# A change to a kernel

A Trainium2 kernel in raw Bass. Each change is traced through the code before it is run; then its result is given, and at the end why.

## The inputs

From the reference program:

~~~python
D_MODEL = 1024
BATCH = 1
SEQ = 256
DEPTH = 2
ROPE_THETA = 10000.0
MLA_HEADS = 8
MLA_NOPE_DIM = 64
MLA_ROPE_DIM = 32
MLA_V_DIM = 64
MLA_Q_RANK = 768
MLA_KV_RANK = 256
Q_BLOCK = 128
NSA_HEADS = 8
NSA_GROUPS = 2
NSA_HEADS_PER_GROUP = NSA_HEADS // NSA_GROUPS
NSA_HEAD_DIM = 64
CMP_BLOCK = 32
CMP_STRIDE = 16
CMP_HIDDEN = 2 * NSA_HEAD_DIM
SEL_BLOCK = 64
SEL_TOPN = 16
WINDOW = 512
NSA_Q_CHUNK = 64
FORCE_SCORE = 1e9
PEER_HEADS = 8
PEER_KEY_DIM = 128
PEER_N_KEYS = 128
PEER_N_EXPERTS = PEER_N_KEYS * PEER_N_KEYS
PEER_TOPK = 16
PEER_TOKEN_CHUNK = 128
DEEPNORM_ALPHA = (2 * DEPTH) ** 0.25
DEEPNORM_BETA = (8 * DEPTH) ** -0.25
LN_EPS = 1e-5
RMS_EPS = 1e-6
NEG_BIG = -1e30
MLA_MIX = MLA_HEADS * MLA_V_DIM
NSA_MIX = NSA_HEADS * NSA_HEAD_DIM
IN_WIDTHS = (MLA_Q_RANK, MLA_KV_RANK, MLA_ROPE_DIM, NSA_MIX,
             6 * NSA_GROUPS * NSA_HEAD_DIM, 3 * NSA_HEADS, 2 * D_MODEL)
IN_WIDTH = sum(IN_WIDTHS)
kernel_name = "hybrid_mla_nsa_peer_deepnorm"
~~~

The reference program's inputs, by name, type and shape:

~~~text
x: float32 [1, 256, 1024]
positions: int32 [1, 256]
ln_in_g: float32 [1024]
ln_in_b: float32 [1024]
w_in: float32 [2, 1024, 4408]
mla_q_norm: float32 [2, 768]
mla_w_uq: float32 [2, 768, 768]
mla_kv_norm: float32 [2, 256]
mla_w_ukv: float32 [2, 256, 1024]
nsa_cmp_k_pe: float32 [2, 32, 64]
nsa_cmp_k_w1: float32 [2, 2048, 128]
nsa_cmp_k_w2: float32 [2, 128, 64]
nsa_cmp_v_pe: float32 [2, 32, 64]
nsa_cmp_v_w1: float32 [2, 2048, 128]
nsa_cmp_v_w2: float32 [2, 128, 64]
w_branch_mla: float32 [2, 512, 1024]
w_branch_nsa: float32 [2, 512, 1024]
w_out: float32 [2, 1024, 1024]
ln1_g: float32 [2, 1024]
ln1_b: float32 [2, 1024]
peer_w_query: float32 [2, 1024, 1024]
peer_sub_keys: float32 [2, 8, 2, 128, 64]
peer_u: float32 [2, 16384, 1024]
peer_v: float32 [2, 16384, 1024]
ln2_g: float32 [2, 1024]
ln2_b: float32 [2, 1024]
~~~

## The kernel

This version passes the check below. Parts that the changes do not touch are left out, as marked.

~~~python
from contextlib import ExitStack
import numpy as np
import concourse.bass as bass
from concourse import mybir
F32 = mybir.dt.float32
F32R = mybir.dt.float32r
I32 = mybir.dt.int32
U32 = mybir.dt.uint32
BF16 = mybir.dt.bfloat16
ALU = mybir.AluOpType
ACT = mybir.ActivationFunctionType
AX = mybir.AxisListType
P = 128
SEQ, D, DEPTH = 256, 1024, 2
TT = SEQ // P
DK = D // P
HEADS = 8
NOPE, ROPE, VDIM = 64, 32, 64
QKD = NOPE + ROPE
Q_RANK, KV_RANK = 768, 256
HD = 64
GROUPS = 2
CMP_BLOCK, CMP_STRIDE = 32, 16
NCMP = (SEQ - CMP_BLOCK) // CMP_STRIDE + 1
NKEYS, TOPK = 128, 16
ALPHA = (2 * DEPTH) ** 0.25
LN_EPS, RMS_EPS, NEG = 1e-5, 1e-6, -1e30
MLA_SCALE, NSA_SCALE = QKD ** -0.5, HD ** -0.5
LOWEST = -3.0e38
TWO_PI = 2 * np.pi
PI_A = 6.28125
PI_B = np.round((TWO_PI - PI_A) * 2.0 ** 20) / 2.0 ** 20
PI_C = float(np.float32(TWO_PI - PI_A - PI_B))
ROUND = 12582912.0
C_KR = Q_RANK + KV_RANK
C_NQ = C_KR + ROPE
C_KV = C_NQ + HEADS * HD
C_NG = C_KV + 6 * GROUPS * HD
C_MG = C_NG + 3 * HEADS
GW = GROUPS * HD
COLS_A = [(C_NQ, 512), (C_KV, GW), (C_KV + 2 * GW, GW), (C_KV + 4 * GW, GW), (C_KV + 5 * GW, GW)]
ROT = HEADS + 3 * GROUPS
COLS_B = [(C_KV + GW, GW), (C_KV + 3 * GW, GW), (C_KR, ROPE), (C_NG, 3 * HEADS)]
WB = 2 * GW + ROPE + 3 * HEADS
SLOTS = 4
N_LAT, N_UQ, N_UKV, N_B, N_A, N_MG, N_BR, N_OUT, N_PQ = 8, 6, 2, 4, 8, 16, 8, 8, 8
MG_EARLY = 2
T_LAT = 0
T_UQ = T_LAT + N_LAT
T_B = T_UQ + N_UQ
T_UKV = T_B + N_B
T_MG = T_UKV + N_UKV
T_A = T_MG + MG_EARLY
T_MG2 = T_A + N_A
T_BR = T_MG2 + N_MG - MG_EARLY
MG_TILE = [T_MG + c for c in range(MG_EARLY)] + [T_MG2 + c for c in range(N_MG - MG_EARLY)]
T_OUT = T_BR + N_BR
T_PQ = T_OUT + N_OUT
FRONT = T_PQ + N_PQ
T_U = FRONT
T_V = T_U + NKEYS
NT = T_V + NKEYS
TURNS = NT // SLOTS
AHEAD = 3
assert NT % SLOTS == 0 and FRONT % SLOTS == 0
A_LAT, A_RMS, A_B, A_HID, A_KCVC, A_CS, A_ATT, A_BR, A_PQ, A_SCR, A_U, A_G = (
    0, 8, 10, 17, 19, 20, 24, 40, 48, 56, 64, 192)
ATT_ORDER = "F0 F1 O0 F2 O1 F3 O2 F4 F5 O3 F6 F7 O4 O5 O6 O7".split()
O_USE = [A_ATT + ATT_ORDER.index(f"O{k}") for k in range(8)]
MG_USE = [12, 13, 14, 15, 16, 18, 22, 23] + [A_ATT + ATT_ORDER.index(f"F{k}") for k in range(8)]
NACC = 256
R_RMS, R_HID, R_KCVC, R_CS, R_O, R_SCR, R_G = 0, 2, 3, 4, 6, 14, 22
NREADY = R_G + SEQ // 4
NG = SEQ // 4
HOTS = 4
X_XT, X_Q, X_K, X_NQ, X_KT, X_CD, X_PC, X_AT, X_XT2, X_PK = 0, 4, 8, 12, 16, 18, 20, 24, 42, 46
NTR = 48
W_UQ, W_UKV, W_A, W_OUT, W_V = range(5)
NWIDE = 5
R_LAT, R_LN1, R_LN2 = TT, TT + 1, 2 * TT + 1
OPEN = 1
UNITS = [("mla", 0), ("mla", 1), ("sel", 0), ("win", 0), ("sel", 1), ("win", 1)]
NU = len(UNITS) * TT
O_OF = [0, 1, 2, 2, 3, 3]
def unit(u):
    tt, i = divmod(u, len(UNITS))
    kind, hg = UNITS[i]
    tr = [X_AT + u] if tt == 0 else [X_AT + 6 + 2 * (u - 6), X_AT + 7 + 2 * (u - 6)]
    return kind, hg, tt, tt * 4 + O_OF[i], tr
class Steps:
    def __init__(self, eng, sem, base, per_pass, apart=None):
        self.eng, self.sem, self.base, self.per_pass, self.n = eng, sem, base, per_pass, 0
        self.apart = apart
    def link(self, ins):
        ins.then_inc(self.sem, 1)
        self.n += 1
        self.eng.wait_ge(self.sem, self.base + self.n)
        if self.apart is not None:
            self.eng.sem_inc(self.apart, 1)
    def mark(self, ins):
        ins.then_inc(self.sem, 1)
        self.n += 1
    def settle(self):
        self.eng.wait_ge(self.sem, self.base + self.n)
        if self.apart is not None:
            self.eng.sem_inc(self.apart, 1)
    def end(self):
        assert self.n == self.per_pass, (self.n, self.per_pass)
def build(nc, t, out):
    with ExitStack() as ctx:
        def sem(name):
            return ctx.enter_context(nc.semaphore(name))
        base = 16512
        def at(name, shape, dt, offset):
            return nc.alloc_sbuf_tensor_at(name, shape, dt, offset=base + offset)
        K = 1024
        big = at("big", [P, NKEYS, SEQ], F32, 0)
# ... lines 118 to 140 left out
        w1 = at("w1", [P, 2, 16, P], F32, 0)
        gates = at("gates", [P, 16, SEQ], F32, 88 * K)
        sq = at("sq", [P, 8, SEQ], F32, 104 * K)
        sc = at("sc", [P, 2, 4, SEQ], F32, 104 * K)
        pT = at("pT", [P, 2, 2, 512], F32, 112 * K)
        pcT = at("pcT", [16, HEADS, SEQ], F32, 120 * K)
        S0 = NKEYS - 16
        o = 128 * K
        xs = at("xs", [P, TT, D], F32, o)
        xT_hi = at("xT_hi", [P, DK, SEQ], F32R, o + 8 * K)
        xT_lo = at("xT_lo", [P, DK, SEQ], F32R, o + 16 * K)
        hot_i = at("hot_i", [P, HOTS, 4, P], F32, o + 8 * K)
        hot_j = at("hot_j", [P, HOTS, 4, P], F32, o + 16 * K)
        w_hi = at("w_hi", [P, SLOTS, SEQ], F32R, o + 16 * K)
        w_lo = at("w_lo", [P, SLOTS, SEQ], F32R, o + 20 * K)
        raw = at("raw", [P, SLOTS, 1024], F32, o + 24 * K)
        lo = at("lo", [P, SLOTS, 1024], F32R, o + 24 * K)
        hi = at("hi", [P, SLOTS, 1024], F32R, o + 40 * K)
        o += 56 * K
        where = [o]
        def small(name, shape, dt=F32):
            size = int(np.prod(shape[1:])) * (2 if dt == BF16 else 4)
            got = at(name, shape, dt, where[0])
            where[0] += (size + 31) // 32 * 32
            assert base + where[0] <= 229344
            return got
# ... lines 167 to 184 left out
        picksT = small("picksT", [P, 3, SEQ])
# ... lines 186 to 211 left out
        w2 = small("w2", [P, 2, HD])
        hid = small("hid", [P, 2, GROUPS * NCMP])
        kc = small("kc", [HD, GROUPS * NCMP])
        vc = small("vc", [16, GROUPS, HD])
        pos_i = small("pos_i", [P, TT], I32)
        pos_f = small("pos_f", [P, TT])
        freq = small("freq", [P, 48])
        ang = at("ang", [P, 4, TT, 48], F32, 0)
        warm = small("warm", [P, 2])
        acc = ctx.enter_context(nc.psum_tensor("acc", [P, 2, 512], F32))
        tr = ctx.enter_context(nc.psum_tensor("tr", [P, 2, 512], F32))
        wide = ctx.enter_context(nc.psum_tensor("wide", [P, TT, 1024], F32))
        loaded = [sem(f"loaded{s}") for s in range(SLOTS)]
        hi_done = sem("hi_done")
        lo_done = sem("lo_done")
        slot_free = [sem(f"slot_free{s}") for s in range(SLOTS)]
        acc_ready = sem("acc_ready")
        acc_read = [sem("acc_read0"), sem("acc_read1")]
        tr_ready = sem("tr_ready")
# ... lines 231 to 273 left out
        hot_i_odd = sem("hot_i_odd")
        hot_j_ready = sem("hot_j_ready")
        w_hi_done = sem("w_hi_done")
        w_lo_done = sem("w_lo_done")
        dve_step = sem("dve_step")
        route_step = sem("route_step")
        ln_step = sem("ln_step")
        pool_step = sem("pool_step")
        warm_step = sem("warm_step")
        stored = sem("stored")
        apart = sem("apart")
        block = ctx.enter_context(nc.Block())
        @block.sync
        def _(sp):
            for free in slot_free:
                sp.sem_inc(free, OPEN)
            sp.dma_start(pos_i[:], t["positions"]).then_inc(pos_loaded, 16)
            sp.dma_start(freq[:], t["freq"].partition_broadcast(P)).then_inc(pos_loaded, 16)
            for tt in range(TT):
                sp.dma_start(xs[:, tt], t["x"][:, tt]).then_inc(x_loaded[tt], 16)
            def load(l, src, first, turns):
                with sp.Fori(0, turns) as q:
                    for s in range(SLOTS):
                        turn = l * TURNS + (q + first // SLOTS)
                        sp.wait_ge(slot_free[s], OPEN + turn)
                        sp.dma_start(raw[:, s], src[l, q * SLOTS + s]).then_inc(loaded[s], 16)
            with sp.Fori(0, DEPTH) as l:
# ... lines 301 to 307 left out
        def _(pool):
            pst = Steps(pool, pool_step, 0, 10)
            def ln_load(i):
                for r in range(2):
                    pool.dma_start(ln_par[:, r], t["ln"][i, r].partition_broadcast(P)).then_inc(ln_loaded, 16)
# ... lines 313 to 327 left out
            def rsqrt(n, a, b):
                pool.wait_ge(var_ready, n + 1)
                nc.gpsimd.tensor_tensor(rstd[:, a:b], var[:, a:b], neg_half[:, a:b], ALU.pow).then_inc(rstd_ready, 1)
            for tt in range(TT):
                rsqrt(tt, tt, tt + 1)
            with pool.Fori(0, DEPTH) as l:
                pool.wait_ge(slot_free[SLOTS - 1], OPEN + l * TURNS)
                pool.dma_start(lat_g[:], t["lat_g"][l]).then_inc(small_loaded, 16)
                pool.dma_start(pe[:], t["cmp_pe"][l]).then_inc(small_loaded, 16)
                pool.dma_start(w2[:], t["cmp_w2"][l]).then_inc(small_loaded, 16)
                rsqrt(5 * l + R_LAT, 0, 2 * TT)
                pool.wait_ge(slot_free[(T_MG - 1) % SLOTS], OPEN + l * TURNS + (T_MG - 1) // SLOTS + 1)
                pool.dma_start(w1[:], t["cmp_w1"][l]).then_inc(w1_loaded, 16)
                pool.wait_ge(tr_ready, l * NTR + X_NQ)
# ... lines 342 to 353 left out
        def _(act):
            def split_hi(l, q, s):
                act.wait_ge(loaded[s], (l * TURNS + q + 1) * 16)
                nc.scalar.activation(hi[:, s], raw[:, s], ACT.Identity).then_inc(hi_done, 1)
            def tile_step(l, n):
                split_hi(l, (n + AHEAD) // SLOTS, (n + AHEAD) % SLOTS)
            def tile_used(l, q, s):
                act.wait_ge(slot_free[s], OPEN + l * TURNS + q + 1)
            def tr_copy(l, i, dst, src):
                act.wait_ge(tr_ready, l * NTR + i + 1)
                nc.scalar.activation(dst, src, ACT.Identity).then_inc(tr_read[i % 2], 1)
            def warm_up(func, n):
                nc.scalar.activation(warm[:, 1:2], warm[:, 0:1], func).then_inc(warm_step, 1)
                act.wait_ge(warm_step, n)
            act.wait_ge(consts_ready, 1)
            nc.scalar.activation(ident_r[:], ident[:], ACT.Identity).then_inc(masks_ready, 1)
# ... lines 370 to 373 left out
            with act.Fori(0, DEPTH) as l:
# ... lines 375 to 377 left out
                def transposed_hi(first, hi_first, dst):
                    for g in range(4):
                        act.wait_ge(tr_ready, l * NTR + first + g + 1)
                        nc.scalar.activation(dst(g), tr[:, (first + g) % 2].rearrange("p (c t) -> p c t", c=4),
                                             ACT.Identity).then_inc(tr_hi, 1)
                def xT_part(g):
                    tt, cg = divmod(g, 2)
                    return xT_hi[:, 4 * cg:4 * cg + 4, tt * P:(tt + 1) * P]
# ... lines 386 to 402 left out
                def gate_copy(c, split=True):
                    n, use = MG_TILE[c], MG_USE[c]
                    tile_used(l, n // SLOTS, n % SLOTS)
                    nc.scalar.activation(gates[:, c], acc[:, use % 2, :SEQ], ACT.Identity).then_inc(acc_read[use % 2], 1)
                    if split:
                        tile_step(l, n)
# ... lines 409 to 414 left out
                def heads_copy(i, part, width, bank, scale=1.0):
                    act.wait_ge(tr_ready, l * NTR + i + 1)
                    nc.scalar.activation(part, tr[:width, bank].rearrange("p (h t) -> p h t", h=4), ACT.Identity,
                                         scale=scale).then_inc(tr_read[bank], 1)
# ... lines 419 to 427 left out
                gate_copy(4)
                act.wait_ge(acc_ready, l * NREADY + R_HID + 1)
                nc.scalar.activation(hid[:], acc[:, A_HID % 2, :2 * GROUPS * NCMP].rearrange("p (c n) -> p c n", c=2),
                                     ACT.Gelu).then_inc(acc_read[A_HID % 2], 1)
                gate_copy(5)
                for tt in range(TT):
                    act.wait_ge(cmp_shifted, l * TT + tt + 1)
                    nc.scalar.activation(cs[:, tt, :, :NCMP], cs[:, tt, :, :NCMP], ACT.Exp).then_inc(cmp_exp, 1)
                gate_copy(6)
# ... lines 437 to 441 left out
                def copy_o(oi):
                    act.wait_ge(acc_ready, l * NREADY + R_O + oi + 1)
                    tt, i = divmod(oi, 4)
                    bank = O_USE[oi] % 2
                    nc.scalar.activation(oT_hi[:, i // 2, 2 * (i % 2):2 * (i % 2) + 2, tt * P:(tt + 1) * P],
                                         acc[:, bank, :256].rearrange("p (c t) -> p c t", c=2), ACT.Identity).then_inc(o_hi, 1)
                def copy_pT(u):
                    for kb, i in enumerate(unit(u)[4]):
                        if i % 2 == 0:
                            tr_copy(l, i, pT[:, u % 2, kb], tr[:, 0])
                def exp_scores(u):
                    tt = unit(u)[2]
                    if u >= 2:
                        act.wait_ge(tr_ready, l * NTR + unit(u - 2)[4][-1] + 1)
                    act.wait_ge(max_ready, l * NU + u + 1)
                    for h in range(4):
                        ins = nc.scalar.activation(sc[:, u % 2, h, :(tt + 1) * P],
                                                   wide[:, u % 2, 256 * h:256 * h + (tt + 1) * P],
                                                   ACT.Exp, bias=negmax[:, u % 2, h:h + 1],
                                                   accum_out=sums[:, u % 2, h:h + 1])
                    ins.then_inc(exp_ready, 1)
# ... lines 463 to 474 left out
                for b in range(2):
                    act.wait_ge(acc_read[b], OPEN + l * (NACC // 2) + A_BR // 2)
                g2 = gates[:].rearrange("p (b c) t -> p b c t", b=2)
                for q in range(4):
                    nc.scalar.activation(g2[:, :, 2 * q:2 * q + 2], g2[:, :, 2 * q:2 * q + 2],
                                         ACT.Sigmoid).then_inc(gates_ready, 1)
                for q in range(4):
                    for e in range(2):
                        tile_step(l, T_BR + 2 * q + e)
                    act.wait_ge(mix_sum, l * 4 + q + 1)
                    nc.scalar.activation(xT_hi[:, 2 * q:2 * q + 2], mix[:, q % 2, 0].rearrange("p (f t) -> p f t", f=2),
                                         ACT.Identity).then_inc(mix_hi, 1)
                for n in range(T_OUT, T_PQ):
                    tile_step(l, n)
                transposed_hi(X_XT2, 4, xT_part)
                warm_up(ACT.Gelu, l * 2 + 2)
                with act.Fori(0, N_PQ // SLOTS) as i:
                    for e in range(SLOTS):
                        tile_used(l, (i + (T_PQ + e) // SLOTS), (T_PQ + e) % SLOTS)
                        nc.scalar.activation(pqT[:, i * SLOTS + e], acc[:, e % 2, :SEQ],
                                             ACT.Identity).then_inc(acc_read[e % 2], 1)
                        split_hi(l, (i + (T_PQ + e + AHEAD) // SLOTS), (T_PQ + e + AHEAD) % SLOTS)
                for i in range(8):
                    c, p = divmod(i, 2)
                    act.wait_ge(acc_ready, l * NREADY + R_SCR + i + 1)
                    nc.scalar.activation(big[:, S0 + 4 * c:S0 + 4 * c + 4, p * P:(p + 1) * P],
                                         acc[:, p].rearrange("p (u n) -> p u n", u=4),
                                         ACT.Identity).then_inc(acc_read[p], 1)
                def gelu_tile(i, e):
                    n = T_U + e
                    tile_used(l, (i * 2 + n // SLOTS), n % SLOTS)
                    nc.scalar.activation(big[:, i * 8 + e], acc[:, e % 2, :SEQ], ACT.Gelu).then_inc(acc_read[e % 2], 1)
                def after_gelu(i, e):
                    n = T_U + e + AHEAD
                    split_hi(l, (i * 2 + n // SLOTS), n % SLOTS)
                with act.Fori(0, NKEYS // 8 - 1) as i:
                    for e in range(8):
                        gelu_tile(i, e)
                        after_gelu(i, e)
                for e in range(8):
                    gelu_tile(NKEYS // 8 - 1, e)
                    if e < 7:
                        after_gelu(NKEYS // 8 - 1, e)
                act.wait_ge(best_ready, l + 1)
                nc.scalar.activation(picks[:, 2], picks[:, 2], ACT.Exp).then_inc(gate_exp, 1)
                after_gelu(NKEYS // 8 - 1, 7)
                def distances(i, e):
                    act.wait_ge(acc_ready, l * NREADY + (R_G + 1 - HOTS) + (i * HOTS + e))
                    for r in range(4):
                        tok = i * (4 * HOTS) + (4 * e + r)
                        ins = nc.scalar.activation(hot_i[:, e % HOTS, r], iota[:], ACT.Abs,
                                                   bias=picksT[:, 0, bass.ds(tok, 1)], scale=-1.0)
                    ins.then_inc(distance_done, 1)
                def one_hot(i, e):
                    if e % 2 == 1:
                        return
                    act.wait_ge(distance_done, l * NG + (i * HOTS + (e + 1)))
                    nc.scalar.activation(hot_i[:, e], hot_i[:, e], ACT.Relu, bias=ones[:, 0:1],
                                         scale=-1.0).then_inc(hot_i_ready, 1)
                act.wait_ge(tr_read[X_PK % 2], OPEN + l * (NTR // 2) + NTR // 2)
                distances(0, 0)
                with act.Fori(0, NG // HOTS - 1) as i:
# ... lines 537 to 543 left out
                def split_w_hi(j, s):
                    nc.scalar.activation(w_hi[:, s], big[:, j], ACT.Identity).then_inc(w_hi_done, 1)
                for b in range(2):
                    act.wait_ge(acc_read[b], OPEN + l * (NACC // 2) + NACC // 2)
                for j in range(AHEAD):
                    split_w_hi(j, j)
# ... lines 550 to 557 left out
        def _(dve):
            def split_lo(l, q, s):
                dve.wait_ge(hi_done, l * NT + q * SLOTS + s + 1)
                nc.vector.tensor_tensor(lo[:, s], raw[:, s], hi[:, s].bitcast(F32), ALU.subtract).then_inc(lo_done, 1)
            def tile_step(l, n):
                split_lo(l, (n + AHEAD) // SLOTS, (n + AHEAD) % SLOTS)
            def tile_used(l, q, s):
                dve.wait_ge(slot_free[s], OPEN + l * TURNS + q + 1)
            def tr_copy(l, i, dst, src):
                dve.wait_ge(tr_ready, l * NTR + i + 1)
                nc.vector.tensor_copy(dst, src).then_inc(tr_read[i % 2], 1)
            def statistics(tt, chain):
                for c in range(2):
                    chain.link(nc.vector.bn_stats(stats[:, tt, c], xs[:, tt, 512 * c:512 * c + 512]))
                dve.sem_inc(apart, 1)
                chain.link(nc.vector.bn_aggr(mv[:, tt], stats[:, tt].rearrange("p c s -> p (c s)")))
            def normalise(tt, nth, loads, chain, meanwhile=None):
                nc.vector.tensor_scalar(var[:, tt:tt + 1], mv[:, tt, 1:2], LN_EPS, None, ALU.add).then_inc(var_ready, 1)
                dve.wait_ge(ln_loaded, loads)
                chain.link(nc.vector.scalar_tensor_tensor(out=xs[:, tt], in0=xs[:, tt], scalar=mv[:, tt, 0:1],
                                                          in1=ln_par[:, 0], op0=ALU.subtract, op1=ALU.mult))
                if meanwhile is not None:
                    meanwhile()
                dve.wait_ge(rstd_ready, nth + 1)
                nc.vector.scalar_tensor_tensor(out=xs[:, tt], in0=xs[:, tt], scalar=rstd[:, tt:tt + 1],
                                               in1=ln_par[:, 1], op0=ALU.mult, op1=ALU.add).then_inc(x_ready, 1)
            dve.sem_inc(mixed_ready, OPEN)
            tab = Steps(dve, tables_step, 0, 19)
# ... lines 586 to 597 left out
            tab.link(nc.vector.scalar_tensor_tensor(out=ang[:, 1], in0=ang[:, 0], scalar=-1.0, in1=ang[:, 0],
                                                    op0=ALU.mult, op1=ALU.max))
            nc.vector.tensor_scalar(ang[:, 1], ang[:, 1], -1.0, float(np.pi / 2), ALU.mult, ALU.add).then_inc(angles_ready, 1)
            chain = Steps(dve, ln_step, 0, TT * 4)
            for tt in range(TT):
# ... lines 603 to 621 left out
            with dve.Fori(0, DEPTH) as l:
                st = Steps(dve, dve_step, l * DVE_STEPS, DVE_STEPS)
                split_lo(l, 0, 0)
                def transposed_lo(first, hi_first, dst_hi, dst_lo):
                    for g in range(4):
                        dve.wait_ge(tr_hi, l * 8 + hi_first + g + 1)
                        nc.vector.tensor_tensor(dst_lo(g), tr[:, (first + g) % 2].rearrange("p (c t) -> p c t", c=4),
                                                dst_hi(g).bitcast(F32), ALU.subtract).then_inc(tr_read[(first + g) % 2], 1)
                def x_part(part):
                    def f(g):
                        tt, cg = divmod(g, 2)
                        return part[:, 4 * cg:4 * cg + 4, tt * P:(tt + 1) * P]
                    return f
                def rotate(dst, src, cos, sin, heads, width, tmp_a, tmp_b, release=None):
                    h = width // 2
                    a = tmp_a[:, :heads * width].rearrange("p (h d) -> p h d", d=width)
                    b = tmp_b[:, :heads * width].rearrange("p (h d) -> p h d", d=width)
                    full = [P, heads, width]
                    half = [P, heads, h]
                    st.link(nc.vector.tensor_tensor(a, src, cos.unsqueeze(1).broadcast_to(full), ALU.mult))
                    st.link(nc.vector.tensor_tensor(b[:, :, :h], src[:, :, h:], sin[:, :h].unsqueeze(1).broadcast_to(half), ALU.mult))
                    st.link(nc.vector.tensor_tensor(b[:, :, h:], src[:, :, :h], sin[:, h:].unsqueeze(1).broadcast_to(half), ALU.mult))
                    if release is not None:
                        release()
                    return nc.vector.tensor_tensor(dst, a, b, ALU.add)
# ... lines 647 to 707 left out
                    def release():
                        nc.vector.tensor_copy(v_win[:, tt], wide[:, tt, ROT * HD:]).then_inc(wide_read[tt], 1)
# ... lines 710 to 769 left out
                def largest(u):
                    keys_n = (unit(u)[2] + 1) * P
                    dve.wait_ge(wide_ready, l * NU + u + 1)
                    nc.vector.tensor_reduce(negmax[:, u % 2], wide[:, u % 2].rearrange("p (h k) -> p h k", h=4)[:, :, :keys_n],
                                            AX.X, ALU.max, negate=True).then_inc(max_ready, 1)
                def weights_out(u):
                    kind, hg, tt, oi, trs = unit(u)
                    dve.wait_ge(exp_ready, l * NU + u + 1)
                    st.link(nc.vector.reciprocal(recip[:, u % 2], sums[:, u % 2]))
                    if kind != "mla":
                        g = ngate[:, tt].rearrange("p (h b) -> p h b", b=3)[:, 4 * hg:4 * hg + 4, 1 if kind == "sel" else 2]
                        st.link(nc.vector.tensor_tensor(recip[:, u % 2], recip[:, u % 2], g, ALU.mult))
                    for h in range(4):
                        s = sc[:, u % 2, h, :(tt + 1) * P]
                        ins = nc.vector.tensor_scalar(s, s, recip[:, u % 2, h:h + 1], None, ALU.mult)
                    ins.then_inc(p_ready, 1)
                def copy_pT(u):
                    for kb, i in enumerate(unit(u)[4]):
                        if i % 2 == 1:
                            tr_copy(l, i, pT[:, u % 2, kb], tr[:, 1])
                def output_lo(oi):
                    tt, i = divmod(oi, 4)
                    bank = O_USE[oi] % 2
                    dve.wait_ge(o_hi, l * 8 + oi + 1)
                    part = (slice(None), i // 2, slice(2 * (i % 2), 2 * (i % 2) + 2), slice(tt * P, (tt + 1) * P))
                    nc.vector.tensor_tensor(oT_lo[part], acc[:, bank, :256].rearrange("p (c t) -> p c t", c=2),
                                            oT_hi[part].bitcast(F32), ALU.subtract).then_inc(acc_read[bank], 1)
# ... lines 797 to 809 left out
                def mixed_lo(q):
                    dve.wait_ge(mix_hi, l * 4 + q + 1)
                    nc.vector.tensor_tensor(xT_lo[:, 2 * q:2 * q + 2], mix[:, q % 2, 0].rearrange("p (f t) -> p f t", f=2),
                                            xT_hi[:, 2 * q:2 * q + 2].bitcast(F32), ALU.subtract).then_inc(mixed_ready, 1)
                for q in range(4):
                    for e in range(2):
# ... lines 816 to 826 left out
                    for e in range(2):
                        dve.wait_ge(acc_read[e], OPEN + l * (NACC // 2) + A_BR // 2 + q + 1)
                    nc.vector.tensor_tensor(mix[:, q % 2, 0], mix[:, q % 2, 0], mix[:, q % 2, 1], ALU.add).then_inc(mix_sum, 1)
                tile_step(l, T_OUT)
                mixed_lo(3)
                for n in range(T_OUT + 1, T_PQ - AHEAD):
                    tile_step(l, n)
                def add_and_norm(nth, last_tile, use, request, loads, meanwhile=None):
                    for tt in range(TT):
                        if tt == 0:
                            dve.wait_ge(half_ready, l * 2 + nth + 1)
                        else:
                            tile_used(l, last_tile // SLOTS, last_tile % SLOTS)
                        nc.vector.scalar_tensor_tensor(out=xs[:, tt], in0=xs[:, tt], scalar=ALPHA, in1=wide[:, tt],
                                                       op0=ALU.mult, op1=ALU.add).then_inc(wide_read[tt], 1)
                        dve.wait_ge(wide_read[tt], OPEN + l * NWIDE + use + 1)
                        statistics(tt, st)
                        normalise(tt, 5 * l + request + tt, loads, st, meanwhile if tt == TT - 1 else None)
# ... lines 845 to 851 left out
                for b in range(2):
                    dve.wait_ge(acc_read[b], OPEN + l * (NACC // 2) + A_U // 2)
                dve.sem_inc(apart, 1)
                def route(i, splits):
                    rt = Steps(dve, route_step, (l * 16 + i) * ROUTE_STEPS, ROUTE_STEPS, apart)
                    kk = [P, TOPK, TOPK]
                    k2 = [P, 2, TOPK, TOPK]
                    unit_places = picks[:, 0:2].rearrange("p a t (h k) -> p a (t h) k", k=TOPK)[:, :, i]
                    unit_gates = picks[:, 2].rearrange("p t (h k) -> p (t h) k", k=TOPK)[:, i]
                    stages = [
                        [lambda: nc.vector.tensor_copy(r_s[:].rearrange("p a n -> p (a n)"), big[:, i + S0])],
                        [lambda p=p: nc.vector.max(r_v[:, p, 0:8], r_s[:, p]) for p in range(2)],
                        [lambda p=p: nc.vector.match_replace(r_s2[:, p], r_v[:, p, 0:8], r_s[:, p], LOWEST) for p in range(2)]
                        + [lambda p=p: nc.vector.max_index(r_i[:, p, 0:8], r_v[:, p, 0:8], r_s[:, p]) for p in range(2)],
                        [lambda p=p: nc.vector.max(r_v[:, p, 8:16], r_s2[:, p]) for p in range(2)],
                        [lambda: nc.vector.tensor_tensor(
                            r_c[:].rearrange("p (a b) -> p a b", a=TOPK), r_v[:, 0].unsqueeze(2).broadcast_to(kk),
                            r_v[:, 1].unsqueeze(1).broadcast_to(kk), ALU.add)]
                        + [lambda p=p: nc.vector.max_index(r_i[:, p, 8:16], r_v[:, p, 8:16], r_s2[:, p]) for p in range(2)],
                        [lambda: nc.vector.max(r_best[:, 0:8], r_c[:]), lambda: nc.vector.tensor_copy(r_if[:], r_i[:])],
                        [lambda: nc.vector.match_replace(r_c2[:], r_best[:, 0:8], r_c[:], LOWEST),
                         lambda: nc.vector.max_index(r_pos[:, 0:8], r_best[:, 0:8], r_c[:])],
                        [lambda: nc.vector.max(r_best[:, 8:16], r_c2[:])],
                        [lambda: nc.vector.max_index(r_pos[:, 8:16], r_best[:, 8:16], r_c2[:]),
                         lambda: nc.vector.tensor_scalar(unit_gates, r_best[:], r_best[:, 0:1], None, ALU.subtract)],
                        [lambda: nc.vector.tensor_scalar(r_ab[:, 0], r_pos[:], 4, None, ALU.logical_shift_right),
                         lambda: nc.vector.tensor_scalar(r_ab[:, 1], r_pos[:], 15, None, ALU.bitwise_and)],
                        [lambda: nc.vector.tensor_copy(r_abf[:], r_ab[:])],
                        [lambda: nc.vector.tensor_tensor(
                            r_eq[:], r_abf[:].unsqueeze(3).broadcast_to(k2),
                            iota[:, :TOPK].unsqueeze(1).unsqueeze(1).broadcast_to(k2), ALU.is_equal)],
                        [lambda: nc.vector.tensor_tensor(
                            r_eq[:], r_eq[:], r_if[:].unsqueeze(2).broadcast_to(k2), ALU.mult)],
                        [lambda: nc.vector.tensor_reduce(unit_places, r_eq[:], AX.X, ALU.add)],
                    ]
                    assert sum(map(len, stages)) == ROUTE_STEPS
                    split_after = [round((len(stages) - 1) * (e + 0.5) / 8) for e in range(8)]
                    for g, stage in enumerate(stages):
                        for ins in stage:
                            rt.mark(ins())
                        for e in range(splits):
                            if split_after[e] == g:
                                after_route(i, e)
                        rt.settle()
                    rt.end()
                def after_route(i, e):
                    n = T_U + e + AHEAD
                    split_lo(l, (i * 2 + n // SLOTS), n % SLOTS)
                with dve.Fori(0, NKEYS // 8 - 1) as i:
                    route(i, 8)
                route(NKEYS // 8 - 1, 8 - AHEAD)
                nc.vector.tensor_copy(gsum[:, 0:1], gsum[:, 0:1]).then_inc(best_ready, 1)
                nc.vector.tensor_copy(places_b[:], picks[:, 1]).then_inc(whole_ready, 1)
                tr_copy(l, X_PK, picksT[:, 0:2], tr[:, X_PK % 2].rearrange("p (k t) -> p k t", k=2))
                after_route(NKEYS // 8 - 1, 5)
                dve.wait_ge(gate_exp, l + 1)
                g = picks[:, 2].rearrange("p t (h k) -> p (t h) k", k=TOPK)
                st.link(nc.vector.tensor_reduce(gsum[:], g, AX.X, ALU.add))
                st.link(nc.vector.reciprocal(gsum[:], gsum[:]))
                nc.vector.tensor_tensor(g, g, gsum[:].unsqueeze(2).broadcast_to([P, TT * HEADS, TOPK]),
                                        ALU.mult).then_inc(picks_ready, 1)
                after_route(NKEYS // 8 - 1, 6)
                tr_copy(l, X_PK + 1, picksT[:, 2], tr[:, (X_PK + 1) % 2, :SEQ])
                for b in range(2):
                    dve.wait_ge(tr_read[b], OPEN + l * (NTR // 2) + NTR // 2)
                dve.sem_inc(apart, 1)
                def gated_rows(i, e):
                    dve.wait_ge(acc_ready, l * NREADY + (R_G + 1 - HOTS) + (i * HOTS + e))
                    dve.wait_ge(apart_j_ready, l * NG + (i * HOTS + (e + 1)))
                    nc.vector.scalar_tensor_tensor(
                        out=hot_j[:, e % HOTS], in0=wide[:, e % HOTS // 2, 512 * (e % 2):512 * (e % 2) + 512].rearrange("p (t j) -> p t j", t=4),
                        scalar=0.0, in1=picksT[:, 2, bass.ds(i * (4 * HOTS) + 4 * e, 4)].unsqueeze(2).broadcast_to([P, 4, P]),
                        op0=ALU.is_equal, op1=ALU.mult).then_inc(hot_j_ready, 1)
                def one_hot(i, e):
                    dve.wait_ge(distance_done, l * NG + (i * HOTS + (e + 1)))
                    nc.vector.tensor_scalar(hot_i[:, e], hot_i[:, e], 0.0, None, ALU.is_equal).then_inc(hot_i_odd, 1)
                def gate_gelu(i, e):
                    dve.wait_ge(acc_ready, l * NREADY + R_G + 1 + (i * HOTS + e))
                    part = big[:, :, bass.ds(i * (4 * HOTS) + 4 * e, 4)].rearrange("p j t -> p t j")
                    nc.vector.tensor_tensor(part, acc[:, e % 2].rearrange("p (t j) -> p t j", t=4), part,
                                            ALU.mult).then_inc(acc_read[e % 2], 1)
                gated_rows(0, 0)
                after_route(NKEYS // 8 - 1, 7)
                gated_rows(0, 1)
                with dve.Fori(0, NG // HOTS - 1) as i:
                    for e in range(HOTS):
                        gated_rows(i, e + 2)
                        if e % 2 == 0:
                            one_hot(i, e + 1)
                        gate_gelu(i, e)
                for e in range(HOTS):
                    if e + 2 < HOTS:
                        gated_rows(NG // HOTS - 1, e + 2)
                    if e % 2 == 0:
                        one_hot(NG // HOTS - 1, e + 1)
                    gate_gelu(NG // HOTS - 1, e)
                def split_w_lo(nth, j, s):
                    dve.wait_ge(w_hi_done, l * NKEYS + nth + 1)
                    nc.vector.tensor_tensor(w_lo[:, s], big[:, j], w_hi[:, s].bitcast(F32), ALU.subtract).then_inc(w_lo_done, 1)
                for b in range(2):
                    dve.wait_ge(acc_read[b], OPEN + l * (NACC // 2) + NACC // 2)
                for j in range(AHEAD):
                    split_w_lo(j, j, j)
# ... lines 955 to 965 left out
        def _(pe_):
            mm = nc.tensor.matmul
            def tile_ready(l, q, s):
                pe_.wait_ge(lo_done, l * NT + q * SLOTS + s + 1)
            def acc_free(l, use):
                pe_.wait_ge(acc_read[use % 2], OPEN + l * (NACC // 2) + use // 2)
            def tr_free(l, use):
                pe_.wait_ge(tr_read[use % 2], OPEN + l * (NTR // 2) + use // 2)
            def wide_free(l, use):
                for tt in range(TT):
                    pe_.wait_ge(wide_read[tt], OPEN + l * NWIDE + use)
            def columns_tile(s, xh, xl, bank):
                for k in range(DK):
                    c = slice(k * P, (k + 1) * P)
                    dst = acc[:, bank, :SEQ]
                    mm(dst, lo[:, s, c], xh[:, k], start=k == 0, stop=False)
                    mm(dst, hi[:, s, c], xl[:, k], start=False, stop=False)
                    ins = mm(dst, hi[:, s, c], xh[:, k], start=False, stop=k == DK - 1)
                ins.then_inc(slot_free[s], 1)
            def rows_tile(s, ah, al, first, last, width, offsets, tts=range(TT)):
                for tt in tts:
                    tok = slice(tt * P, (tt + 1) * P)
                    for k, (a, w) in enumerate(((al, hi), (ah, lo), (ah, hi))):
                        for h, off in enumerate(offsets):
                            ins = mm(wide[:, tt, 512 * h:512 * h + width], a[:, tok], w[:, s, off:off + width],
                                     start=first and k == 0, stop=last and k == 2)
                if TT - 1 in tts:
                    ins.then_inc(slot_free[s], 1)
                elif last:
                    ins.then_inc(half_ready, 1)
# ... lines 996 to 999 left out
            with pe_.Fori(0, DEPTH) as l:
                def transpose_x(first, nth):
                    for g in range(4):
                        tt, cg = divmod(g, 2)
                        pe_.wait_ge(x_ready, nth + tt + 1)
                        tr_free(l, first + g)
                        for c in range(4):
                            ins = nc.tensor.transpose(tr[:, (first + g) % 2, c * P:(c + 1) * P],
                                                      xs[:, tt, (4 * cg + c) * P:(4 * cg + c + 1) * P], ident[:])
                        ins.then_inc(tr_ready, 1)
                def xT_written(first):
                    for b in range(2):
                        pe_.wait_ge(tr_read[b], OPEN + l * (NTR // 2) + first // 2 + 2)
# ... lines 1013 to 1027 left out
                def latent_ready(c):
                    pe_.wait_ge(acc_read[c % 2], OPEN + l * (NACC // 2) + (A_LAT + c) // 2 + 1)
                wide_free(l, W_UQ)
                for c in range(N_UQ):
# ... lines 1032 to 1037 left out
                for q in range(N_B):
# ... lines 1039 to 1041 left out
                    for kk in range(2):
                        k = 2 * q + kk
                        c = slice(kk * WB, (kk + 1) * WB)
                        for tt in range(TT):
# ... lines 1046 to 1049 left out
                            ins = mm(dst, xT_hi[:, k, tok], hi[:, s, c], start=False, stop=k == DK - 1)
                    ins.then_inc(slot_free[s], 1)
                wide_free(l, W_UKV)
                for c in range(N_UKV):
# ... lines 1054 to 1057 left out
                def gate_tile(c):
                    n = MG_TILE[c]
                    acc_free(l, MG_USE[c])
                    tile_ready(l, n // SLOTS, n % SLOTS)
                    columns_tile(n % SLOTS, xT_hi, xT_lo, MG_USE[c] % 2)
# ... lines 1063 to 1069 left out
                def transpose_heads(use, sources, rows):
                    tr_free(l, use)
                    pe_.sem_inc(apart, 1)
                    for j, src in enumerate(sources):
                        ins = nc.tensor.transpose(tr[:rows, use % 2, j * P:(j + 1) * P], src, ident[:])
                    ins.then_inc(tr_ready, 1)
# ... lines 1076 to 1143 left out
                def transpose_p(u):
                    kind, hg, tt, oi, trs = unit(u)
                    pe_.wait_ge(p_ready, l * NU + u + 1)
                    for kb, use in enumerate(trs):
                        transpose_heads(use, [sc[:, u % 2, h, kb * P:(kb + 1) * P] for h in range(4)], P)
# ... lines 1149 to 1154 left out
                    def out(h):
                        return acc[(h % 2) * HD:(h % 2) * HD + HD, bank, (h // 2) * P:(h // 2 + 1) * P]
                    def pairs(x):
                        return [x[:, par::2] for par in range(2)]
# ... lines 1159 to 1191 left out
                for b in range(2):
                    pe_.wait_ge(acc_read[b], OPEN + l * (NACC // 2) + A_BR // 2)
                for c in range(N_BR):
                    n = T_BR + c
# ... lines 1196 to 1198 left out
                    for f in range(2):
                        for k in range(4):
# ... lines 1201 to 1204 left out
                            ins = mm(dst, hi[:, s, w], oT_hi[:, c % 2, k], start=False, stop=k == 3)
                    ins.then_inc(slot_free[s], 1)
                wide_free(l, W_OUT)
                for k in range(N_OUT - SLOTS):
# ... lines 1209 to 1221 left out
                with pe_.Fori(0, N_PQ // SLOTS) as i:
                    for e in range(SLOTS):
                        s, q = (T_PQ + e) % SLOTS, (T_PQ + e) // SLOTS
                        pe_.wait_ge(acc_read[e % 2], OPEN + l * (NACC // 2) + (i * 2 + (A_PQ + e) // 2))
                        tile_ready(l, (i + q), s)
                        columns_tile(s, xT_hi, xT_lo, e % 2)
                pe_.wait_ge(keys_loaded, l * 16 + 16)
                for b in range(2):
                    pe_.wait_ge(acc_read[b], OPEN + l * (NACC // 2) + A_SCR // 2)
                for c in range(4):
                    for p in range(2):
# ... lines 1233 to 1235 left out
                            tt, h = divmod(4 * c + r, HEADS)
                            ins = mm(acc[:, p, r * P:(r + 1) * P], pqT[rows, h, tt * P:(tt + 1) * P], keys[rows, h],
                                     start=True, stop=True)
                        ins.then_inc(acc_ready, 1)
                with pe_.Fori(0, NKEYS // 8) as i:
                    for e in range(8):
                        s, q = (T_U + e) % SLOTS, (T_U + e) // SLOTS
                        pe_.wait_ge(acc_read[e % 2], OPEN + l * (NACC // 2) + (i * 4 + (A_U + e) // 2))
                        tile_ready(l, (i * 2 + q), s)
                        columns_tile(s, xT_hi, xT_lo, e % 2)
                pe_.wait_ge(best_ready, l + 1)
                transpose_heads(X_PK, [picks[:, a, tt] for a in range(2) for tt in range(TT)], P)
                pe_.wait_ge(picks_ready, l + 1)
                transpose_heads(X_PK + 1, [picks[:, 2, tt] for tt in range(TT)], P)
                pe_.wait_ge(whole_ready, 3 + l + 1)
                for b in range(TT):
                    pe_.wait_ge(wide_read[b], OPEN + l * NWIDE + W_V)
                def apart_j(tt, i, e):
                    dst = wide[:, e // 2, 512 * (e % 2):512 * (e % 2) + 512].rearrange("p (t j) -> p t j", t=4)
                    mm(dst, places_b[:, tt], ident_b[:, bass.ds(i * (4 * HOTS) + 4 * e, 4)].unsqueeze(2).broadcast_to([P, 4, P]),
                       start=True, stop=False)
                    mm(dst, ones_b[0:1], minus_iota[0:1].unsqueeze(1).broadcast_to([1, 4, P]),
                       start=False, stop=True).then_inc(apart_j_ready, 1)
                def gates_of(i, e):
                    pe_.wait_ge(acc_read[e % 2], OPEN + l * (NACC // 2) + (i * 2 + (A_G + e) // 2))
                    if e % 2 == 0:
                        pe_.wait_ge(hot_i_ready, l * (NG // 2) + (i * 2 + (e // 2 + 1)))
                    else:
                        pe_.wait_ge(hot_i_odd, l * (NG // 2) + (i * 2 + (e // 2 + 1)))
                    pe_.wait_ge(hot_j_ready, l * NG + (i * HOTS + (e + 1)))
                    for r in range(4):
                        ins = mm(acc[:, e % 2, r * P:(r + 1) * P], hot_i[:, e, r], hot_j[:, e, r], start=True, stop=True)
                    ins.then_inc(acc_ready, 1)
                def step(i, nxt):
                    for e in range(HOTS):
                        gates_of(i, e)
                        if nxt is not None:
                            apart_j(*nxt, e)
# ... lines 1274 to 1284 left out
                def v_tile(i, e, first, last, tts=range(TT)):
                    s, q = (T_V + e) % SLOTS, (T_V + e) // SLOTS
                    pe_.wait_ge(w_lo_done, l * NKEYS + (i * SLOTS + (e + 1)))
                    tile_ready(l, (i + q), s)
                    rows_tile(s, w_hi[:, s], w_lo[:, s], first, last, 512, (0, 512), tts)
# ... lines 1290 to 1297 left out
DVE_STEPS = 74
ROUTE_STEPS = 25
def lay_out(a):
    L = DEPTH
    w_in = a["w_in"]
    def columns(w, first, width=P):
        part = w[:, first:first + width]
        return part.reshape(-1, P, width).transpose(1, 0, 2).reshape(P, -1)
# ... lines 1306 to 1329 left out
    def odd_even(x, width):
        return x.reshape(L, 16, 2, HD, width).transpose(0, 2, 3, 1, 4).reshape(L, P, 16, width)
# ... lines 1332 to 1348 left out
def kernel(**inputs):
    import concourse.bacc as bacc
    from concourse.bass_utils import run_bass_kernel_spmd
    arrays = lay_out({k: np.asarray(v) for k, v in inputs.items()})
    nc = bacc.Bacc("TRN2", target_bir_lowering=False, num_devices=1)
    t = {k: nc.dram_tensor(f"in_{k}", v.shape, mybir.dt.from_np(v.dtype), kind="ExternalInput").ap()
         for k, v in arrays.items()}
    out = nc.dram_tensor("out_0", (P, TT, D), F32, kind="ExternalOutput").ap()
    build(nc, t, out)
    r = run_bass_kernel_spmd(nc, [{f"in_{k}": v for k, v in arrays.items()}], core_ids=[0])
    return r.results[0]["out_0"].transpose(1, 0, 2).reshape(1, SEQ, D)
~~~

## The check

Each version is built for the chip and then run in the instruction-level simulator with its race detector on. The run must end, and the outputs must be finite and agree with the reference within bounds. A version can fail by a data race, a semaphore race, a deadlock, NaN or inf, wrong values, a read of memory that it has not written, or a refusal by the build. The simulator fills memory that was never written with NaN and refuses most reads of bytes that still belong to an earlier tile.

## Change 1, to the kernel above

~~~diff
--- before.py
+++ after.py
@@ -147,8 +147,8 @@
         S0 = NKEYS - 16
         o = 128 * K
         xs = at("xs", [P, TT, D], F32, o)
-        xT_hi = at("xT_hi", [P, DK, SEQ], F32R, o + 8 * K)
-        xT_lo = at("xT_lo", [P, DK, SEQ], F32R, o + 16 * K)
+        xT = at("xT", [P, 2, DK, SEQ], F32R, o + 8 * K)
+        xT_hi, xT_lo = xT[:, 0], xT[:, 1]
         hot_i = at("hot_i", [P, HOTS, 4, P], F32, o + 8 * K)
         hot_j = at("hot_j", [P, HOTS, 4, P], F32, o + 16 * K)
         w_hi = at("w_hi", [P, SLOTS, SEQ], F32R, o + 16 * K)
@@ -218,6 +218,7 @@
         freq = small("freq", [P, 48])
         ang = at("ang", [P, 4, TT, 48], F32, 0)
         warm = small("warm", [P, 2])
+        cross = picksT[:, 0:2]
         acc = ctx.enter_context(nc.psum_tensor("acc", [P, 2, 512], F32))
         tr = ctx.enter_context(nc.psum_tensor("tr", [P, 2, 512], F32))
         wide = ctx.enter_context(nc.psum_tensor("wide", [P, TT, 1024], F32))
@@ -280,6 +281,8 @@
         ln_step = sem("ln_step")
         pool_step = sem("pool_step")
         warm_step = sem("warm_step")
+        cross_ready = sem("cross_ready")
+        gelu_done = sem("gelu_done")
         stored = sem("stored")
         apart = sem("apart")
         block = ctx.enter_context(nc.Block())
@@ -500,21 +503,26 @@
                     nc.scalar.activation(big[:, S0 + 4 * c:S0 + 4 * c + 4, p * P:(p + 1) * P],
                                          acc[:, p].rearrange("p (u n) -> p u n", u=4),
                                          ACT.Identity).then_inc(acc_read[p], 1)
-                def gelu_tile(i, e):
+                def cross_copy(i, e):
                     n = T_U + e
                     tile_used(l, (i * 2 + n // SLOTS), n % SLOTS)
-                    nc.scalar.activation(big[:, i * 8 + e], acc[:, e % 2, :SEQ], ACT.Gelu).then_inc(acc_read[e % 2], 1)
+                    nc.scalar.activation(cross[:, e % 2], acc[:, e % 2, SEQ:], ACT.Identity).then_inc(cross_ready, 1)
+                def gelu(i, e):
+                    act.wait_ge(acc_read[e % 2], OPEN + l * (NACC // 2) + (i * 4 + ((A_U + e) // 2 + 1)))
+                    nc.scalar.activation(big[:, i * 8 + e], big[:, i * 8 + e], ACT.Gelu).then_inc(gelu_done, 1)
                 def after_gelu(i, e):
                     n = T_U + e + AHEAD
                     split_hi(l, (i * 2 + n // SLOTS), n % SLOTS)
                 with act.Fori(0, NKEYS // 8 - 1) as i:
                     for e in range(8):
-                        gelu_tile(i, e)
+                        cross_copy(i, e)
                         after_gelu(i, e)
+                        gelu(i, e)
                 for e in range(8):
-                    gelu_tile(NKEYS // 8 - 1, e)
+                    cross_copy(NKEYS // 8 - 1, e)
                     if e < 7:
                         after_gelu(NKEYS // 8 - 1, e)
+                    gelu(NKEYS // 8 - 1, e)
                 act.wait_ge(best_ready, l + 1)
                 nc.scalar.activation(picks[:, 2], picks[:, 2], ACT.Exp).then_inc(gate_exp, 1)
                 after_gelu(NKEYS // 8 - 1, 7)
@@ -894,23 +902,34 @@
                                 after_route(i, e)
                         rt.settle()
                     rt.end()
-                def after_route(i, e):
+                def sum_tile(i, e):
+                    dve.wait_ge(cross_ready, l * NKEYS + (i * 8 + (e + 1)))
+                    nc.vector.tensor_tensor(big[:, i * 8 + e], acc[:, e % 2, :SEQ], cross[:, e % 2],
+                                            ALU.add).then_inc(acc_read[e % 2], 1)
+                def next_lo(i, e):
                     n = T_U + e + AHEAD
                     split_lo(l, (i * 2 + n // SLOTS), n % SLOTS)
+                def after_route(i, e):
+                    sum_tile(i, e)
+                    next_lo(i, e)
                 with dve.Fori(0, NKEYS // 8 - 1) as i:
                     route(i, 8)
                 route(NKEYS // 8 - 1, 8 - AHEAD)
                 nc.vector.tensor_copy(gsum[:, 0:1], gsum[:, 0:1]).then_inc(best_ready, 1)
                 nc.vector.tensor_copy(places_b[:], picks[:, 1]).then_inc(whole_ready, 1)
+                after_route(NKEYS // 8 - 1, 5)
+                for e in range(6, 8):
+                    sum_tile(NKEYS // 8 - 1, e)
+                for b in range(2):
+                    dve.wait_ge(acc_read[b], OPEN + l * (NACC // 2) + A_G // 2)
                 tr_copy(l, X_PK, picksT[:, 0:2], tr[:, X_PK % 2].rearrange("p (k t) -> p k t", k=2))
-                after_route(NKEYS // 8 - 1, 5)
                 dve.wait_ge(gate_exp, l + 1)
                 g = picks[:, 2].rearrange("p t (h k) -> p (t h) k", k=TOPK)
                 st.link(nc.vector.tensor_reduce(gsum[:], g, AX.X, ALU.add))
                 st.link(nc.vector.reciprocal(gsum[:], gsum[:]))
                 nc.vector.tensor_tensor(g, g, gsum[:].unsqueeze(2).broadcast_to([P, TT * HEADS, TOPK]),
                                         ALU.mult).then_inc(picks_ready, 1)
-                after_route(NKEYS // 8 - 1, 6)
+                next_lo(NKEYS // 8 - 1, 6)
                 tr_copy(l, X_PK + 1, picksT[:, 2], tr[:, (X_PK + 1) % 2, :SEQ])
                 for b in range(2):
                     dve.wait_ge(tr_read[b], OPEN + l * (NTR // 2) + NTR // 2)
@@ -931,7 +950,8 @@
                     nc.vector.tensor_tensor(part, acc[:, e % 2].rearrange("p (t j) -> p t j", t=4), part,
                                             ALU.mult).then_inc(acc_read[e % 2], 1)
                 gated_rows(0, 0)
-                after_route(NKEYS // 8 - 1, 7)
+                dve.wait_ge(gelu_done, l * NKEYS + NKEYS)
+                next_lo(NKEYS // 8 - 1, 7)
                 gated_rows(0, 1)
                 with dve.Fori(0, NG // HOTS - 1) as i:
                     for e in range(HOTS):
@@ -981,6 +1001,12 @@
                     mm(dst, lo[:, s, c], xh[:, k], start=k == 0, stop=False)
                     mm(dst, hi[:, s, c], xl[:, k], start=False, stop=False)
                     ins = mm(dst, hi[:, s, c], xh[:, k], start=False, stop=k == DK - 1)
+                ins.then_inc(slot_free[s], 1)
+            def expert_tile(s, bank):
+                for k in range(DK):
+                    c = slice(k * P, (k + 1) * P)
+                    mm(acc[:, bank].rearrange("p (a t) -> p a t", a=2), hi[:, s, c], xT[:, :, k], start=k == 0, stop=False)
+                    ins = mm(acc[:, bank, SEQ:], lo[:, s, c], xT[:, 0, k], start=False, stop=k == DK - 1)
                 ins.then_inc(slot_free[s], 1)
             def rows_tile(s, ah, al, first, last, width, offsets, tts=range(TT)):
                 for tt in tts:
@@ -1242,7 +1268,7 @@
                         s, q = (T_U + e) % SLOTS, (T_U + e) // SLOTS
                         pe_.wait_ge(acc_read[e % 2], OPEN + l * (NACC // 2) + (i * 4 + (A_U + e) // 2))
                         tile_ready(l, (i * 2 + q), s)
-                        columns_tile(s, xT_hi, xT_lo, e % 2)
+                        expert_tile(s, e % 2)
                 pe_.wait_ge(best_ready, l + 1)
                 transpose_heads(X_PK, [picks[:, a, tt] for a in range(2) for tt in range(TT)], P)
                 pe_.wait_ge(picks_ready, l + 1)
~~~

### Trace

1. The diff, hunk by hunk.
- Hunk 1: `xT_hi` and `xT_lo` become views `xT[:, 0]`, `xT[:, 1]` of one F32R tensor `[P, 2, 8, 256]` at `o + 8K`.
- Hunk 2: `cross = picksT[:, 0:2]`, F32 `[P, 2, 256]`.
- Hunk 3: semaphores `cross_ready`, `gelu_done`.
- Hunk 4 (ACT): `cross_copy` copies `acc[:, e % 2, SEQ:]` to `cross`; `gelu` runs in place on `big[:, i*8+e]` after a wait on `acc_read`.
- Hunk 5 (DVE): `sum_tile` writes `big` from `acc[:, e%2, :SEQ] + cross` and takes over the `acc_read` increment; the tail is reordered.
- Hunk 6 (DVE): wait on `gelu_done`.
- Hunks 7, 8 (PE): `expert_tile` replaces `columns_tile` in the U loop.

2. Layout. Each half is 8 × 256 × 4 = 8192 bytes, so `xT[:, 1]` starts at `o + 16K`, as `xT_lo` did. No space is added. `sum_tile` takes one PSUM tensor input and one SBUF input; the Trainium skill, PSUM — Partial Sum Buffer, allows VectorE at most one PSUM tensor input. The wide matmul has 2 × 256 = 512 fp32 output columns, exactly one bank.

3. Values. At k = 0 `start=True` clears the bank's bits and writes all 512 columns: hi·xh in 0..255, hi·xl in 256..511. The second matmul adds lo·xh onto 256..511, whose bits are now set. Trips k = 1..7 add. The sum of both halves is the three products of `columns_tile`. Gelu then follows the sum, so the arithmetic is kept.

4. Constants, l = 0. T_PQ = 60, FRONT = T_U = 68, NT = 324, TURNS = 81. A_U = 64, so tile m = 8i + e is use 64 + m. PE waits `acc_read[e%2] >= 1 + 32 + m//2`; ACT's `gelu` waits for `1 + 33 + m//2`, reached by `sum_tile(m)`. At m = 0 that is 34; at m = 127 it is 1 + 60 + 36 = 97 = OPEN + A_G//2. DVE issues 120 + 5 + 1 + 2 = 128 sums, 64 per bank, which matches the 128 increments ACT gave before.

5. Bank and `cross` ordering. PE tile m → `slot_free` → `cross_copy(m)` → `cross_ready >= m + 1` → `sum_tile(m)` → `acc_read` → PE tile m + 2. ACT and DVE read the bank one after the other. `cross_copy(m+2)` rewrites `cross[:, m%2]` only after PE tile m + 2, which waited for sum m. The last `tr_copy` into `picksT[:, 0:2]` follows `dve.wait_ge(acc_read[b], ... A_G // 2)` = 97, so sums 126 and 127 are complete. For l = 1, the ACT reads of `picksT[:, 0]` in `distances` precede `distance_done`, `gates_of` and everything after in PE's stream, hence the first `cross_copy`.

6. Does the main loop lock? DVE order: sum m, then `split_lo(71 + m)`, waiting `hi_done >= 72 + m`. ACT order: `cross_copy(m)`, `split_hi(71 + m)`, `gelu(m)`. m = 0: tiles 68 to 70 were split earlier (the DVE side partly in left-out lines 845 to 851). PE runs tile 68, ACT copies, splits tile 71, whose slot 3 was freed by tile 67, then waits for sum 0, which needs only the copy. m = 64: the load of tile 135 needs tile 131 = U tile 63 done, already past. Every wait points at an earlier m or at an earlier step of the same m, with no cycle.

7. The tail, i = 15. DVE runs sums 120 to 124 with splits up to tile 195, raises `best_ready`, then sum 125, `split_lo(196)`, sums 126, 127. PE tile 126 (n = 194) and 127 (n = 195) have their `lo` and need sums 124, 125. ACT does `split_hi(196)` at e = 5, needing the load after tile 192. `gelu(127)` follows sum 127, then `best_ready`, `gate_exp`, `split_hi(198)`. DVE's `gelu_done >= 128` is met before `gated_rows(0, 1)`, and it orders all Gelu writes before `gate_gelu`. The tail ends.

8. `big` also holds the scores. `S0 = NKEYS - 16` = 112, and ACT writes them to `big[:, S0 + 4c : S0 + 4c + 4]`. `route(i)` reads row 112 + i in its first stage: `tensor_copy(r_s..., big[:, i + S0])`. The expert rows 8i + e land on score rows in trips 14 and 15. Previously ACT wrote row m after PE tile m, which needed `split_lo(68 + m)`, issued three tiles ahead; tile 126 came only after `after_route(15, 3)`, well after route 15's first `settle`. Now DVE writes row m in `after_route(i, e)` itself. Question: is a score row written before its route reads it?

9. By hand. Route 14 reads row 126 in stage 0, and `rt.settle()` waits for that copy. `split_after` = round(13 × (e + 0.5)/8) = 1, 2, 4, 6, 7, 9, 11, 12, so no sum is issued in stage 0. Route 14's sums write rows 112 to 119, read by routes 0 to 7 long before. Route 15 reads row 127 in stage 0 and settles; its sums write rows 120 to 124, read by routes 8 to 12. Rows 125, 126, 127 are written after route 15. Each overwrite follows a settled read, so the scores survive.

10. Rows 0 to 111 of `big` alias front-phase tensors (`w1`, `gates`, `sc` and left-out ones). Sum m follows `cross_ready`, which follows PE tile m, the same ancestor the old ACT write had. `gelu(m)` reads row m after the increment on the sum that wrote it.

11. Same-engine neighbours. Hunk 5 leaves `tensor_copy(places_b...)` before a `tensor_tensor`; they share no bytes. `sum_tile` and `split_lo` share none. The Trainium skill, VectorE: DVE Perf Modes, warns about two SBUF inputs in different quadrants; all operands start at partition 0. In `route`, `after_route` now issues a wait on `cross_ready` and another instruction before `rt.settle()`, and neither touches `route_step`, so ROUTE_STEPS stays 25. `hi[:, s]` is rewritten by `split_hi` after a load that waited on `slot_free`, carried by the last matmul, and matmuls complete in program order.

12. Can a new wait be met by different increments? `cross_ready` and `gelu_done` have one producer, ACT, with totals 128 per layer matching `l * NKEYS`. `acc_read[b]` changes producer from ACT (score copies, up to 33) to DVE; the first sum on a bank follows PE tile m, which waited for 33, so the increments are ordered. Later increments come from `gate_gelu` on DVE, after the wait for 97. ACT waiting for 34 + m//2 cannot be overtaken: sum m + 2 needs `cross_copy(m+2)`, later in ACT's stream. `gelu_done` for l = 1 rises only after DVE's layer-0 wait has passed.

13. Shape forms. The moving operand `xT[:, :, k]` is `[P, 2, 256]` with a step of 2048 elements inside the 4096-element row, against a `[P, 2, 256]` output; `apart_j` uses three-dimensional operands of the same kind, and the step fits 16 bits. Both matmuls carry differing regions and only the second sets `stop`; the Trainium skill, PSUM — Partial Sum Buffer, states that the last flag has no observable effect on the chip. How left-out lines use `xT_hi`, now an access pattern and no longer a tensor, is not shown.

14. Weighing. No printed line yields a race, a lock or a wrong sum. The riskiest new access is the reuse of `picksT[:, 0:2]` as `cross`, closed by the wait on `acc_read[b]` at `A_G // 2` before `tr_copy`; next comes the score overwrite, closed by the stage-0 `rt.settle()`. Residual risk lies in the missing stop on columns 0..255 and in the left-out lines. A pass is expected.

Verdict before the run: it passes the check (chance of passing: 77 in 100).

### Result

The version passed the check. It also gave the right result on a Trainium2 chip.

## Why change 1 passed

A near version read memory that it had not written, or went out of bounds:

~~~text
RuntimeError: Attempt to read data for sbuf tensor xT_80 (id: 37) accessed memory that's potentially conflicting with
  - xT_hi_81 (line 115, 
~~~

From that version to this one:

~~~diff
--- before.py
+++ after.py
@@ -149,6 +149,5 @@
         xs = at("xs", [P, TT, D], F32, o)
         xT = at("xT", [P, 2, DK, SEQ], F32R, o + 8 * K)
-        xT_hi = at("xT_hi", [P, DK, SEQ], F32R, o + 8 * K)
-        xT_lo = at("xT_lo", [P, DK, SEQ], F32R, o + 16 * K)
+        xT_hi, xT_lo = xT[:, 0], xT[:, 1]
         hot_i = at("hot_i", [P, HOTS, 4, P], F32, o + 8 * K)
         hot_j = at("hot_j", [P, HOTS, 4, P], F32, o + 16 * K)
@@ -922,4 +921,6 @@
                 for e in range(6, 8):
                     sum_tile(NKEYS // 8 - 1, e)
+                for b in range(2):
+                    dve.wait_ge(acc_read[b], OPEN + l * (NACC // 2) + A_G // 2)
                 tr_copy(l, X_PK, picksT[:, 0:2], tr[:, X_PK % 2].rearrange("p (k t) -> p k t", k=2))
                 dve.wait_ge(gate_exp, l + 1)
@@ -950,7 +951,7 @@
                                             ALU.mult).then_inc(acc_read[e % 2], 1)
                 gated_rows(0, 0)
+                dve.wait_ge(gelu_done, l * NKEYS + NKEYS)
                 next_lo(NKEYS // 8 - 1, 7)
                 gated_rows(0, 1)
-                dve.wait_ge(gelu_done, l * NKEYS + NKEYS)
                 with dve.Fori(0, NG // HOTS - 1) as i:
                     for e in range(HOTS):
~~~

The weakest place is the new operand `xT[:, :, k]` in `expert_tile`, which reads both halves under the name `xT`. The rule comes from the check and the message: the simulator refuses most reads of bytes last written under another tensor's name.

The line `xT_hi, xT_lo = xT[:, 0], xT[:, 1]` keeps it right. Writers such as `transposed_hi(X_XT2, 4, xT_part)` and `mixed_lo` go through these views, so the bytes belong to `xT`. Each half is 8 × 256 × 4 = 8192 bytes, so the addresses are unchanged.

The near version kept `xT_hi = at("xT_hi", ...)` at `o + 8 * K` and `xT_lo` at `o + 16 * K` as separate tensors beside `xT`. No printed line wrote `xT` itself. The message reports a read of `xT_80` conflicting with `xT_hi_81`; the reader is likely the first matmul of `expert_tile`, which the message does not name. The bytes coincide, so the refusal alone does not show that the near version would compute wrongly on a chip (not run). The other two hunks add the wait on `acc_read[b]` and move the wait on `gelu_done`; the message reports neither.

`hot_i`, `hot_j`, `w_hi` and `w_lo` overlay the same range in the passing version. They are read under the names they are written under, and `xT` is rewritten in each layer before `expert_tile` reads it.

The trace in hindsight. Steps 3 to 9 decided the forecast: the sum, the counts 34 and 97, the tail and the score rows all hold. The risk that the near version exposed was not tested: step 2 checked only the addresses of the views and did not ask under which name the bytes of `xT` are written; step 14 ranked `cross` first. Steps 6 and 10 rested partly on left-out lines, and step 13 left their use of `xT_hi` open. The pass settles that doubt. The pass and the right result on the chip settle the missing `stop` on columns 0 to 255 for this kernel.

To carry over. When a change adds a tensor with `at(...)` over the bytes of existing tensors so that one operand can read them together, check that the writers reach those bytes through views of the new tensor; equal addresses do not satisfy the simulator.
